# A change to a kernel

A Trainium2 kernel in raw Bass. Each change is traced through the code before it is run; then its result is given, and at the end why.

## The inputs

From the reference program:

~~~python
D_MODEL = 1024
BATCH = 1
SEQ = 256
DEPTH = 1
HEAD_DIM = 64
N_HEADS_MOBA = 8
N_HEADS_RWKV = 8
W_MOBA = N_HEADS_MOBA * HEAD_DIM
W_RWKV = N_HEADS_RWKV * HEAD_DIM
MOBA_BLOCK = 256
MOBA_TOPK = 3
Q_CHUNK = 32
NUM_BUCKETS = 32
MAX_DISTANCE = 1024
D_FF = 2816
DECAY_LORA = 64
AAA_LORA = 64
GATE_LORA = 160
RMS_EPS = 1e-6
GN_EPS = HEAD_DIM * 1e-5
IN_COLS = 3 * W_MOBA + 3 * W_RWKV + 2 * D_MODEL
kernel_name = "hybrid_moba_rwkv7_macaron"
_drawn_inputs = setup_inputs
def setup_inputs(seed: int = 0) -> dict:
    key = jax.random.key(seed)
    ks = iter(jax.random.split(key, 48))
    L, D = DEPTH, D_MODEL
    nrm = lambda shape, s: s * jax.random.normal(next(ks), shape, jnp.float32)
    uni = lambda shape, lo, hi: jax.random.uniform(next(ks), shape, jnp.float32, lo, hi)
    return {
        "x": jax.random.normal(next(ks), (BATCH, SEQ, D), jnp.float32),
        "rel_bias": nrm((NUM_BUCKETS, N_HEADS_MOBA), 0.1),
        "norm_ffn1": 1.0 + nrm((L, D), 0.05),
        "ffn1_gate": _dense(next(ks), (L, D, D_FF), D),
        "ffn1_up": _dense(next(ks), (L, D, D_FF), D),
        "ffn1_down": _dense(next(ks), (L, D_FF, D), D_FF),
        "norm_mix": 1.0 + nrm((L, D), 0.05),
        "w_in": _dense(next(ks), (L, D, IN_COLS), D),
        "mix_rkv": uni((L, 3, W_RWKV), 0.0, 1.0),
        "mix_wag": uni((L, 3, D), 0.0, 1.0),
        "w_lora_a": _dense(next(ks), (L, D, DECAY_LORA), D),
        "w_lora_b": _dense(next(ks), (L, DECAY_LORA, W_RWKV), DECAY_LORA, 0.1),
        "w0": uni((L, W_RWKV), -6.5, -1.5),
        "a_lora_a": _dense(next(ks), (L, D, AAA_LORA), D),
        "a_lora_b": _dense(next(ks), (L, AAA_LORA, W_RWKV), AAA_LORA, 0.1),
        "a0": nrm((L, W_RWKV), 0.1),
        "g_lora_a": _dense(next(ks), (L, D, GATE_LORA), D),
        "g_lora_b": _dense(next(ks), (L, GATE_LORA, W_RWKV), GATE_LORA),
        "k_k": 0.85 + nrm((L, W_RWKV), 0.05),
        "k_a": 1.0 + nrm((L, W_RWKV), 0.05),
        "r_k": nrm((L, N_HEADS_RWKV, HEAD_DIM), 0.1),
        "ln_x_w": 1.0 + nrm((L, W_RWKV), 0.05),
        "ln_x_b": nrm((L, W_RWKV), 0.02),
        "proj_a": _dense(next(ks), (L, W_MOBA, D), W_MOBA),
        "proj_b": _dense(next(ks), (L, W_RWKV, D), W_RWKV),
        "w_out": _dense(next(ks), (L, D, D), D),
        "norm_ffn2": 1.0 + nrm((L, D), 0.05),
        "ffn2_gate": _dense(next(ks), (L, D, D_FF), D),
        "ffn2_up": _dense(next(ks), (L, D, D_FF), D),
        "ffn2_down": _dense(next(ks), (L, D_FF, D), D_FF),
        "norm_final": 1.0 + nrm((D,), 0.05),
    }
def setup_inputs(seed=0):
    import zlib
    import numpy as np
    out = dict(_drawn_inputs(seed))
    spreads = {}
    factors = {'rel_bias': 6.669,
     'w_lora_a': 8.0,
     'w_lora_b': 8.0,
     'a_lora_a': 4.762,
     'a_lora_b': 4.783,
     'a0': 4.563,
     'k_k': 5.559,
     'k_a': 3.994,
     'ln_x_w': 4.118,
     'ln_x_b': 8.0,
     'norm_ffn2': 2.935}
    for name, (base, spread) in spreads.items():
        noise = np.random.default_rng([zlib.crc32(name.encode()), seed]).standard_normal(out[name].shape)
        drawn = base * np.exp(spread * noise) if base else spread * noise
        out[name] = __import__('jax').numpy.asarray(drawn.astype(out[name].dtype))
    for name, factor in factors.items():
        out[name] = (out[name] * factor).astype(out[name].dtype)
    return out
~~~

## The kernel

This version passes the check below. Parts that the changes do not touch are left out, as marked.

~~~python
from contextlib import ExitStack
import concourse.bass as bass
from concourse import mybir
import numpy as np
F32 = mybir.dt.float32
F32R = mybir.dt.float32r
ALU = mybir.AluOpType
ACT = mybir.ActivationFunctionType
P = 128
T = 256
D = 1024
KD = D // P
# ... lines 13 to 15 left out
H = 8
HD = 64
WM = H * HD
HT = WM // P
# ... lines 20 to 22 left out
NB, MAXD = 32, 1024
# ... lines 24 to 40 left out
VECS = {}
# ... lines 42 to 44 left out
    VECS[_name] = (sum(c for _, c in VECS.values()), _cols)
NVEC = sum(c for _, c in VECS.values())
# ... lines 47 to 49 left out
C_SUI, C_EPS = len(CONSTS) * P, len(CONSTS) * P + HD
C_HOT = C_EPS + 2
C_NEG = C_HOT + 384
C_ALL = C_NEG + 384
def shape_constants():
# ... lines 55 to 69 left out
    c[:, C_SUI:C_SUI + HD] = i % HD == np.arange(HD)[None, :]
# ... lines 71 to 73 left out
    exact = NB // 2
    large = exact + (np.log(np.maximum(n, exact).astype(np.float32) / np.float32(exact))
                     / np.float32(np.log(MAXD / exact)) * np.float32(NB - exact)).astype(np.int32)
    bucket = np.where(n < exact, n, np.minimum(large, NB - 1))
    c[:NB, C_HOT:C_HOT + 384] = np.arange(NB)[:, None] == bucket[None, :]
    c[:H, C_NEG:C_NEG + 384] = np.where(dist < 0, NEG, 0.0)[None, :]
    return c
SIGNALS = """
x_in0 x_in1 vec_in ident_in const_in gain1_in gain1_T gain1_ready vecT x_T x_loaded vec_ready
# ... lines 83 to 85 left out
bias_row bias_row_sb bias_out bias_in bias_flip bias_ready
lora_in pads_zero h_diff xw_ready xa_ready xg_ready
# ... lines 88 to 94 stand in the diff
pair_done pair_ready n_ready g2_ready t2_done
u_done iu_ready level_done t2_ready inv_ready invT_ready
# ... lines 97 to 101 left out
def trunk(nc, A, consts, out):
    bias_dram = nc.dram_tensor("bias_rows", (H, 384), F32, kind="Internal").ap()
    with ExitStack() as ctx:
        def sb(name, shape, dt=F32, scope=ctx):
            return scope.enter_context(nc.sbuf_tensor(name, shape, dt))
        sg = {n: ctx.enter_context(nc.semaphore(n)) for n in SIGNALS}
        w_landed = [ctx.enter_context(nc.semaphore(f"w_landed{i}")) for i in range(2)]
        bank = [ctx.enter_context(nc.psum_tensor(f"bank{i}", [P, 512], F32)) for i in range(8)]
# ... lines 110 to 113 left out
        cst = sb("cst", [P, C_ALL])
        vec = sb("vec", [P, NVEC])
# ... lines 116 to 120 left out
        def mat(name):
            return cst[:, CCOL[name]:CCOL[name] + P]
        ident, flip = mat("ident"), mat("flip")
# ... lines 124 to 126 left out
        with ExitStack() as sc:
# ... lines 128 to 136 left out
            vec_rows = sb("vec_rows", [NVEC, P], scope=sc)
            rel = sb("rel", [NB, H], scope=sc)
        with ExitStack() as mix:
            def mb(name, shape, dt=F32, scope=mix):
                return sb(name, shape, dt, scope)
# ... lines 142 to 147 left out
            kkn = mb("kkn", [P, HT, T])
            tmp = mb("tmp", [P, HT, T])
            aa = mb("aa", [P, HT, T])
            AR = mb("AR", [P, 2, HT, T])
            kt = mb("kt", [P, HT, T])
            gg = mb("gg", [P, HT, T])
# ... lines 154 to 159 stand in the diff
            xa0, xa1 = gates[:, 0:KD], gates[:, KD:2 * KD]
            diff = AR[:, :, :, :].rearrange("p a j t -> p (a j) t")
# ... lines 162 to 164 left out
            with ExitStack() as sc:
# ... lines 166 to 173 left out
                with ExitStack() as sc2:
                    laB = mb("laB", [AL, 2 * WM], scope=sc2)[:, 0:WM]
                    lgA = mb("lgA", [P, KD, GL], scope=sc2)
                flat = aa[:].rearrange("p j t -> p (j t)")
                lwA = flat[:, 0:KD * DL].rearrange("p (c n) -> p c n", c=KD)
                laA = flat[:, KD * DL:2 * KD * DL].rearrange("p (c n) -> p c n", c=KD)
                lwB = run[:].rearrange("p a b -> p (a b)")[0:DL, 0:WM]
                flat = gg[:].rearrange("p j t -> p (j t)")
                lgB0, lgB1 = flat[:, 0:WM], flat[0:GL - P, WM:2 * WM]
# ... lines 183 to 185 left out
            with ExitStack() as sc:
                bias_w = mb("bias_w", [P, H, T], scope=sc)
# ... lines 188 to 190 left out
                stat = mb("stat", [P, H, 8], scope=sc)
            with ExitStack() as sc:
                vt = mb("vt", [P, 2, WM], scope=sc)
                bct = mb("bct", [P, 2, WM], scope=sc)
                kct = mb("kct", [P, 2, WM], scope=sc)
                NR = mb("NR", [P, H, 2, P], scope=sc)
                KK = mb("KK", [P, H, 2, P], scope=sc)
                G = mb("G", [P, H, P], scope=sc)
                TT = mb("TT", [P, H, P], scope=sc)
                IU = mb("IU", [P, H, P], scope=sc)
                phi = mb("phi", [P, 2, 2, HT, C], scope=sc)
                state = mb("state", [P, NCH, HT, C], scope=sc)
                AX = mb("AX", [P, 2, H, P], scope=sc)
                gs = mb("gs", [P, 2 * H], scope=sc)
                gx = mb("gx", [P, HT, P], scope=sc)
                AS = IU
            with ExitStack() as sc:
# ... lines 208 to 210 left out
                mg = mb("mg", [P, KD, T], scope=sc)
                mhi = mb("mhi", [P, KD, T], F32R, scope=sc)
# ... lines 213 to 219 stand in the diff
                  A["ffn2_gate"][0].rearrange("(c p) f -> p c f", p=P)]
        up_w = [A["ffn1_up"][0].rearrange("(c p) f -> p c f", p=P),
# ... lines 222 to 230 left out
        def vector_rows(engine, name, signal):
            (at, cols), src = VECS[name], A[name]
            flat = {1: "d -> d", 2: "l d -> (l d)", 3: "l a d -> (l a d)"}[len(src.shape)]
            src = (src if len(src.shape) == 1 else src.rearrange(flat)).rearrange("(c p) -> c p", p=P)
            engine.dma_start(vec_rows[at:at + cols, :], src).then_inc(signal, 16)
        block = ctx.enter_context(nc.Block())
        @block.sync
        def _(sp):
            def load(n, half, slot, src, kts=KD, first=0):
                if not isinstance(n, int) or n >= 2:
                    sp.wait_ge(sg["lo_ready"], n - 1)
                sp.dma_start(raw[slot][:, first:first + kts], src).then_inc(w_landed[slot], 16)
            xs = A["x"][0].rearrange("(j p) d -> p j d", p=P)
            sp.dma_start(cst[:, 0:P], consts[:, 0:P]).then_inc(sg["ident_in"], 16)
            for half in range(2):
                ds = slice(half * D // 2, (half + 1) * D // 2)
                sp.dma_start(x_tok[:, :, ds], xs[:, :, ds]).then_inc(sg[f"x_in{half}"], 16)
            for f, base, down in FFN:
                load(base, base // 2, 0, gate_w[f][:, :, 0:W])
                if f == 0:
                    sp.dma_start(cst[:, P:C_ALL], consts[:, P:C_ALL]).then_inc(sg["const_in"], 16)
                load(base + 1, base // 2, 1, up_w[f][:, :, 0:W])
                if f == 0:
                    for name in list(VECS)[1:]:
                        vector_rows(sp, name, sg["vec_in"])
                    sp.dma_start(rel[:], A["rel_bias"]).then_inc(sg["vec_in"], 16)
# ... lines 257 to 296 left out
        def _(pool):
# ... lines 298 to 304 left out
                        nc.gpsimd.tensor_tensor(sqsum[:], pair, pair, ALU.mult).then_inc(sg["sq_sum"], 1)
# ... lines 306 to 309 left out
                        nc.gpsimd.tensor_tensor(sqsum[:], sqsum[:], sq[:], ALU.add).then_inc(sg["sq_sum"], 1)
# ... lines 311 to 331 left out
            def mixed(which, dst, signal):
# ... lines 333 to 336 left out
                nc.gpsimd.tensor_tensor(dst, dst, h_m[:, :, 1:T + 1], ALU.add).then_inc(signal, 1)
# ... lines 338 to 342 left out
            pool.dma_start(bias_w[:], bass.AP(bias_dram.tensor, 0, [[1, P], [384, H], [1, T]])).then_inc(sg["bias_in"], 16)
# ... lines 344 to 346 left out
        def _(act):
            def hi(n, half, slot, kts=KD):
                act.wait_ge(w_landed[slot], 16 * half)
# ... lines 350 to 354 left out
            def rms_root(q, cols=slice(0, T + 2)):
                act.wait_ge(sg["mean_sq"], q + 1)
                nc.scalar.activation(rstd[:, cols], bank[4][:, cols], ACT.Sqrt,
                                     bias=cst[:, C_EPS:C_EPS + 1]).then_inc(sg["rms_ready"], 1)
            def h_hi(q, j, src, dst):
                act.wait_ge(sg["gained"], q * KD + 2 * j + 2)
                nc.scalar.activation(dst[:, 2 * j:2 * j + 2], src[:, 2 * j:2 * j + 2],
                                     ACT.Copy).then_inc(sg["hhi_ready"], 1)
            def ffn(f, base, down):
                extra = EXTRA2 if f else 0
                g0 = NG * f
                def body(i, nexts):
# ... lines 367 to 369 left out
                    nexts[1]()
                    act.wait_ge(sg["hid_prod"], i + (g0 + 1))
# ... lines 372 to 378 stand in the diff
                body(NG - 1, [lambda s=s: hi(down + s, down // 2 + 1 + extra, s) for s in range(2)])
                for s in range(NDOWN):
# ... lines 381 to 388 left out
            vector_rows(act, "norm_ffn1", sg["gain1_in"])
            hi_at(0)
# ... lines 391 to 396 stand in the diff
            def attend(i):
                if 1 <= i <= H:
                    act.wait_ge(sg["pt_done"], i)
                    if i >= 3:
                        act.wait_ge(sg["pv_done"], i - 2)
                    nc.scalar.activation(pt[:, (i - 1) % 2], bank[2 + (i - 1) % 2][:, 0:3 * P],
                                         ACT.Copy).then_inc(sg["pt_ready"], 1)
                if i < H:
                    act.wait_ge(sg["negmax"], i + 1)
                    for q, (lo_, hi_) in enumerate(((0, 2 * P), (2 * P, 3 * P))):
                        nc.scalar.activation(lg[:, i % 2, lo_:hi_], lg[:, i % 2, lo_:hi_], ACT.Exp,
                                             bias=stat[:, i, 2 + q:3 + q],
                                             accum_out=stat[:, i, 4 + q:5 + q]).then_inc(sg["exp_done"], 1)
                if i >= 2 and i % 2 == 1:
                    act.wait_ge(sg["pv_done"], i - 1)
                    j = (i - 3) // 2
                    nc.scalar.activation(yahi[:, j], bank[4 + j % 2][:, 0:T], ACT.Copy).then_inc(sg["ya_hi"], 1)
            n = N_RKV
            rms_root(1)
# ... lines 416 to 422 left out
            for j in range(HT):
                nc.scalar.activation(tmp[:, j], bank[6 + j // 2][:, (j % 2) * T:(j % 2 + 1) * T], ACT.Sigmoid,
                                     bias=v("w0", j)).then_inc(sg["sig_w"], 1)
            act.wait_ge(sg["a_done"], 1)
            for j in range(HT):
                nc.scalar.activation(aa[:, j], bank[2 + j // 2][:, (j % 2) * T:(j % 2 + 1) * T], ACT.Sigmoid,
                                     bias=v("a0", j)).then_inc(sg["a_ready"], 1)
            act.wait_ge(sg["sig_w"], HT)
            nc.scalar.activation(dec[:, :, 1:C + 1], tmp[:].rearrange("p j (q c) -> p (j q) c", c=C), ACT.Exp,
                                 scale=-EXP_HALF).then_inc(sg["decay_ready"], 1)
            act.wait_ge(sg["pads_zero"], 5)
            nc.scalar.activation(idec[:, :, 1:C + 1], tmp[:].rearrange("p j (q c) -> p (j q) c", c=C), ACT.Exp,
                                 scale=EXP_HALF).then_inc(sg["decay_ready"], 1)
            for c in range(6, 20):
                n = N_RKV + c
                hi_at(n + 2)
                if c == 7:
                    act.wait_ge(sg["kk_sq_in"], 1)
                    act.wait_ge(sg["decay_ready"], 2)
                    nc.scalar.activation(tmp[:], kkn[:], ACT.Square).then_inc(sg["kk_sq"], 1)
                if c == 8:
                    act.wait_ge(sg["tg_done"], 1)
# ... lines 445 to 464 stand in the diff
            for q in range(4):
                if q == 1:
                    attend(9)
                act.wait_ge(sg["vt_done"], 2 * q + 1)
                arr = (vt, None, bct, kct)[q]
                dst = AX[:, 0, :, 0:HD] if arr is None else arr[:, 0].rearrange("p (h n) -> p h n", n=HD)
                nc.scalar.activation(dst, bank[0][:].rearrange("p (h n) -> p h n", n=HD),
                                     ACT.Copy).then_inc(sg["vt_ready"], 1)
            def norm_square(J):
                ts = slice(J * P, (J + 1) * P)
                act.wait_ge(sg["gdiff"], J + 1)
                nc.scalar.activation(tmp[:, :, ts], yy[:, :, ts], ACT.Square).then_inc(sg["gsq"], 1)
            def norm_root(J):
                act.wait_ge(sg["gvar"], J + 1)
                nc.scalar.activation(gs[:, 0:H], bank[NORM_BANKS[J][1]][:, 0:H], ACT.Sqrt,
                                     bias=cst[:, C_EPS + 1:C_EPS + 2]).then_inc(sg["gstd"], 1)
# ... lines 481 to 524 left out
            for c in range(4):
                if c == 3:
                    h_hi(2, c, h_f, hhi_f)
# ... lines 528 to 533 stand in the diff
            act.wait_ge(sg["final_T"], 2)
            for g in range(2):
                nc.scalar.activation(out_tok[:, 1, g * 512:(g + 1) * 512], bank[FINAL[g][1]][:], ACT.Identity,
                                     scale=rstd[:, T + 1:T + 2]).then_inc(sg["final_copied_act"], 1)
        @block.vector
        def _(dve):
            chain = [0]
            def link(ins):
                chain[0] += 1
                ins.then_inc(sg["dve_chain"], 1)
                dve.wait_ge(sg["dve_chain"], chain[0])
            def lo(n, slot, kts=KD):
                dve.wait_ge(sg["hi_ready"], n + 1)
                nc.vector.tensor_tensor(wlo[slot][:, 0:kts], raw[slot][:, 0:kts],
                                        whi[slot][:, 0:kts].bitcast(F32), ALU.subtract).then_inc(sg["lo_ready"], 1)
            GAINS = ("norm_ffn1", "norm_mix", "norm_ffn2", "norm_final")
            def gain(q, j, dst):
                for m in range(2):
                    nc.vector.tensor_scalar(dst[:, 2 * j + m], x[:, 2 * j + m], v(GAINS[q], 2 * j + m), None,
                                            ALU.mult).then_inc(sg["gained"], 1)
            def h_lo(q, j, src, hh, hl):
# ... lines 555 to 557 left out
            def inverse_rms(q, cols=slice(0, T + 2)):
                dve.wait_ge(sg["rms_ready"], q + 1)
                nc.vector.reciprocal(rstd[:, cols], rstd[:, cols]).then_inc(sg["rstd_ready"], 1)
                dve.wait_ge(sg["rstd_ready"], q + 1)
            def ffn(f, base, down):
                g0 = NG * f
                def body(i, nexts):
# ... lines 565 to 580 left out
                    nc.vector.tensor_tensor(hid_lo[:, bass.ds(i * 2, 2)], prod[:],
                                            hid_hi[:, bass.ds(i * 2, 2)].bitcast(F32),
# ... lines 583 to 589 stand in the diff
                body(NG - 1, [lambda s=s: lo(down + s, s) for s in range(2)])
                q, hv = 2 * f + 1, (h_m1, h_f)[f]
                for s in range(NDOWN):
# ... lines 593 to 595 left out
                    if s + 2 < NDOWN or f == 0:
                        lo(down + s + 2, s % 2, KS[(s + 2) % 3] if s + 2 < NDOWN else KD)
# ... lines 598 to 621 left out
            for j in range(4):
                gain(0, j, h_f)
# ... lines 624 to 633 stand in the diff
            inverse_rms(1)
            dve.wait_ge(sg["hlo_ready"], 8)
            nc.vector.tensor_tensor(h_m1, h_m1, rstd[:, 0:T].unsqueeze(1).to_broadcast([P, KD, T]),
                                    ALU.mult).then_inc(sg["h_ready"], 1)
            def take(c):
                dve.wait_ge(sg["multiplied"], N_RKV + c + 1)
                src = bank[c % 2][:].rearrange("p (m t) -> p m t", m=2)
                if c in (10, 11):
                    for j in range(2):
                        last = nc.vector.tensor_scalar(va[:, j, (c - 10) * W:(c - 9) * W], src[:, j],
                                                       rstd[:, T + j:T + j + 1], None, ALU.mult)
                elif c in (6, 7):
                    last = nc.vector.scalar_tensor_tensor(out=qk[:, 2 * (c - 6):2 * (c - 6) + 2], in0=src,
                                                          scalar=HD ** -0.5, in1=rstd2, op0=ALU.mult, op1=ALU.mult)
                else:
                    dst = (rkv[:, 2 * c:2 * c + 2, 1:T + 1] if c < 6 else qk[:, 2 * (c - 6):2 * (c - 6) + 2] if c < 10
                           else gates[:, 2 * (c - 12):2 * (c - 12) + 2])
                    last = nc.vector.tensor_tensor(dst, src, rstd2, ALU.mult)
                last.then_inc(sg["mix_taken"], 1)
            def shift_mix(which, dst, chunk):
                dve.wait_ge(sg["mix_taken"], chunk)
                src = rkv[:, which * HT:(which + 1) * HT]
                link(nc.vector.tensor_tensor(kt[:], src[:, :, 0:T], src[:, :, 1:T + 1], ALU.subtract))
                for j in range(HT):
                    last = nc.vector.scalar_tensor_tensor(out=dst[:, j], in0=kt[:, j], scalar=v("mix_rkv", which * HT + j),
# ... lines 659 to 668 stand in the diff
                s = bank[6 + i % 2]
                nc.vector.tensor_tensor(lg[:, i % 2, 0:2 * P], s[:, 0:2 * P], bias[:, i, 0:2 * P],
# ... lines 671 to 676 left out
                link(nc.vector.reduce_max(stat[:, i, 1:2], lg[:, i % 2, 2 * P:3 * P], mybir.AxisListType.X))
                nc.vector.tensor_scalar(stat[:, i, 2:4], stat[:, i, 0:2], -1.0, None,
                                        ALU.mult).then_inc(sg["negmax"], 1)
            def probabilities(i):
                if i < H:
                    dve.wait_ge(sg["exp_done"], 2 * i + 2)
                    link(nc.vector.reciprocal(stat[:, i, 6:8], stat[:, i, 4:6]))
# ... lines 684 to 692 left out
            for c in range(20):
# ... lines 694 to 706 left out
                if c == 3:
# ... lines 708 to 710 left out
                    last.then_inc(sg["kk_sq_in"], 1)
                if c == 5:
                    shift_mix(2, vv, 6)
                if c == 6:
# ... lines 715 to 720 left out
                    link(nc.vector.tensor_tensor_scan(dec[:].rearrange("p a b -> p (a b)"),
# ... lines 722 to 725 left out
                    for j in range(HT):
                        last = nc.vector.tensor_scalar(kt[:, j], aa[:, j], 1.0, v("k_a", j), ALU.subtract, ALU.mult)
                    link(last)
                    link(nc.vector.scalar_tensor_tensor(out=k[:], in0=kt[:], scalar=1.0, in1=k[:],
                                                        op0=ALU.add, op1=ALU.mult))
                if c == 7:
                    nc.vector.tensor_tensor(view(kt), view(k), inv_run, ALU.mult)
                    dve.wait_ge(sg["xg_ready"], KD + 1)
                    link(nc.vector.tensor_tensor(AR[:, 1].rearrange("p j (q c) -> p (j q) c", c=C), view(r), run_t,
                                                 ALU.mult))
                    nc.vector.tensor_tensor(dpc, cst[:, C_SUI:C_SUI + C].unsqueeze(1).to_broadcast([P, HT * NCH, C]),
                                            run_end.to_broadcast([P, HT * NCH, C]), ALU.mult).then_inc(sg["ab_ready"], 1)
                if c == 8:
                    for j in range(HT):
# ... lines 740 to 764 stand in the diff
                    nc.vector.tensor_tensor(view(kc), view(kt), run_end.to_broadcast([P, HT * NCH, C]),
                                            ALU.mult).then_inc(sg["kc_ready"], 1)
                if c == 15:
                    dve.wait_ge(sg["bonus_done"], 2)
                    for j in range(HT):
                        last = nc.vector.tensor_scalar(k[:, j], k[:, j], v("ln_x_b", j), None, ALU.add)
                    last.then_inc(sg["bonus_done"], 1)
                if c >= 11:
                    probabilities(c - 11)
            for q in range(4):
# ... lines 775 to 780 left out
                dst = AX[:, 1, :, 0:HD] if arr is None else arr[:, 1].rearrange("p (h n) -> p h n", n=HD)
                nc.vector.tensor_copy(dst, bank[1][:].rearrange("p (h n) -> p h n", n=HD)).then_inc(sg["tok_ready"], 1)
            eye4 = ident.unsqueeze(1).to_broadcast([P, 4, P])
# ... lines 784 to 789 left out
            def norm_scale(J):
                dve.wait_ge(sg["gstd"], J + 1)
                link(nc.vector.reciprocal(gs[:, H:2 * H], gs[:, 0:H]))
                nc.vector.tensor_copy(gx[:].rearrange("p j (a n) -> p (j a) n", a=2),
                                      gs[:, H:2 * H].unsqueeze(2).to_broadcast([P, H, HD])).then_inc(sg["gscale"], 1)
            def norm_apply(J):
# ... lines 796 to 799 left out
                dve.wait_ge(sg["bonus_done"], 3)
# ... lines 801 to 804 left out
                dve.wait_ge(sg["g_ready"], 2)
                nc.vector.tensor_tensor(kt[:, :, ts], yy[:, :, ts], gg[:, :, ts], ALU.mult).then_inc(sg["yb_ready"], 1)
            for J in range(2):
                def mask(name, n):
                    return mat(name).unsqueeze(1).to_broadcast([P, n, P])
                for q in range(8):
                    dve.wait_ge(sg["pair_done"], 8 * J + q + 1)
                    par, pos, dst = q % 2, q // 2 % 2, (NR, KK)[q // 4]
                    heads = dst[:, 4 * pos + par:4 * pos + par + 3:2]
                    src = bank[2 + q % 4][:].rearrange("p (h a t) -> p h a t", h=2, a=2)
# ... lines 815 to 852 left out
                for c in range(2):
                    src = bank[6 + c][:].rearrange("p (a j n) -> p a j n", a=2, j=HT)
# ... lines 855 to 885 left out
            for c in range(4):
# ... lines 887 to 889 left out
                link(nc.vector.tensor_tensor(mg[:, 2 * c:2 * c + 2], gates[:, KD + 2 * c:KD + 2 * c + 2],
                                             bank2(2 * (c % 2) + 1), ALU.mult))
                nc.vector.tensor_tensor(mg[:, 2 * c:2 * c + 2], mg[:, 2 * c:2 * c + 2], pa[:, c % 2],
                                        ALU.add).then_inc(sg["merged"], 1)
                if c < 3:
                    lo(N_PROJ + c + 2, c % 2)
# ... lines 896 to 898 left out
                if c == 3:
                    lo(N_PROJ + c + 2, c % 2)
            for c in range(4):
                dve.wait_ge(sg["multiplied"], N_OUT + c + 1)
                nc.vector.tensor_tensor(x[:, 2 * c:2 * c + 2], x[:, 2 * c:2 * c + 2], bank2(4 + c % 2),
# ... lines 904 to 906 left out
                if c == 3:
                    h_lo(2, c, h_f, hhi_f, hlo_f)
# ... lines 909 to 914 stand in the diff
            for g in range(2):
                nc.vector.tensor_scalar(out_tok[:, 0, g * 512:(g + 1) * 512], bank[FINAL[g][0]][:],
                                        rstd[:, T:T + 1], None, ALU.mult).then_inc(sg["final_copied"], 1)
        @block.tensor
        def _(pe):
            mm = nc.tensor.matmul
            def part(dst, lhsT, rhs, start=False):
                return mm(dst, lhsT, rhs, start=start, stop=True, skip_group_check=True)
            def three(dst, slot, k_, cols, xh, xl, start, stop):
                mm(dst, whi[slot][:, k_, cols], xl, start=start, stop=False)
                mm(dst, wlo[slot][:, k_, cols], xh, start=False, stop=False)
                return mm(dst, whi[slot][:, k_, cols], xh, start=False, stop=stop)
            def mean_square(q, cols=True):
                pe.wait_ge(sg["sq_sum"], 4 * q + 4)
                if cols:
                    for a in range(2):
                        part(bank[4][:, 0:T], mat("mean_d"), sqsum[:, a], a == 0)
                for j in range(2):
                    for a in range(2):
                        last = part(bank[4][:, T + j:T + j + 1], sqsum[:, a, j * P:(j + 1) * P],
                                    mat("mean_d")[:, 0:1], not cols and a + j == 0)
                last.then_inc(sg["mean_sq"], 1)
            def columns(dst, slot, hh, hl, q=None, ks=range(KD)):
                for m in range(2):
                    if q is not None and m == 1:
                        mean_square(q)
                    for c in ks:
                        if q is not None and m == 0 and c % 2 == 0:
                            pe.wait_ge(sg["hlo_ready"], 4 * q + c // 2 + 1)
                        last = three(dst[:, m * T:(m + 1) * T], slot, c, slice(m * P, (m + 1) * P),
                                     hh[:, c], hl[:, c], c == ks[0], c == ks[-1])
                return last
            def ffn(f, base, down, q):
                g0 = NG * f
                def chunk(i, s, q_=None):
                    pe.wait_ge(sg["lo_ready"], 2 * i + (base + 1 + s))
                    if not isinstance(i, int) or i + g0 > 0:
# ... lines 952 to 957 stand in the diff
                    chunk(i, 1)
                with pe.Fori(0, D // W // 2) as jp:
                    for t in range(6):
                        part_, s, half = t % 3, t % 2, t // 3
# ... lines 962 to 964 left out
                        for m in range(2):
                            if part_ == 0:
                                pe.wait_ge((sg["x_ffn_even"], sg["x_ffn_odd"])[m], 2 * jp + (f * (D // W) + half + 1))
# ... lines 968 to 975 left out
            for q in range(4):
                pe.wait_ge(sg[f"x_in{q // 2}"], 16)
                for c in range(2):
                    for j in range(2):
                        last = nc.tensor.transpose(bank[q][:, c * T + j * P:c * T + (j + 1) * P],
                                                   x_tok[:, j, (2 * q + c) * P:(2 * q + c + 1) * P], ident)
# ... lines 982 to 992 stand in the diff
                pe.wait_ge(sg["lo_ready"], N_RKV + c + 1)
                if not isinstance(c, int) or c >= 2:
# ... lines 995 to 1001 left out
            def lora_in(dst, w, xs, rows):
                for c in range(KD):
                    last = mm(dst, w[:, c, rows], xs[:, c], start=c == 0, stop=c == KD - 1)
# ... lines 1005 to 1011 left out
            for j in range(HT):
                last = part(bank[6 + j // 2][:, (j % 2) * T:(j % 2 + 1) * T], lwB[:, j * P:(j + 1) * P], tws[:],
# ... lines 1014 to 1016 left out
            for j in range(HT):
                last = part(bank[2 + j // 2][:, (j % 2) * T:(j % 2 + 1) * T], laB[:, j * P:(j + 1) * P], tas[:],
                            True)
            last.then_inc(sg["a_done"], 1)
            product(6, 0)
            product(7, 1)
# ... lines 1023 to 1050 stand in the diff
                    part(bank[6 + i % 2][:, 0:2 * P], qk[bs, j, P:2 * P], qk[bs, HT + j], True)
                    part(bank[6 + i % 2][:, 2 * P:3 * P], qk[bs, j, 0:P], qk[bs, HT + j, 0:P])\
                        .then_inc(sg["s_done"], 1)
                if 1 <= i <= H:
                    h = i - 1
                    pe.wait_ge(sg["prob_ready"], 2 * (h + 1))
                    if h >= 2:
                        pe.wait_ge(sg["pt_ready"], h - 1)
                    b = bank[2 + h % 2]
                    nc.tensor.transpose(b[:, 0:P], lg[:, h % 2, 2 * P:3 * P], ident)
                    nc.tensor.transpose(b[:, P:2 * P], lg[:, h % 2, 0:P], ident)
                    nc.tensor.transpose(b[:, 2 * P:3 * P], lg[:, h % 2, P:2 * P], ident).then_inc(sg["pt_done"], 1)
                if i >= 2:
                    h = i - 2
# ... lines 1065 to 1071 stand in the diff
                    part(bank[4 + j % 2][bs, 0:T], va[:, 0, h * HD:(h + 1) * HD], pt[:, h % 2, 0:T], True)
                    part(bank[4 + j % 2][bs, P:T], va[:, 1, h * HD:(h + 1) * HD], pt[:, h % 2, T:3 * P])\
                        .then_inc(sg["pv_done"], 1)
            for c in range(10, 12):
                pe.wait_ge(sg["lo_ready"], N_RKV + c + 1)
                pe.wait_ge(sg["mix_taken"], c - 1)
                for j in range(2):
                    ts = slice(j * P, (j + 1) * P)
                    dst = bank[c % 2][:, j * T:(j + 1) * T]
                    for k_ in range(KD):
                        mm(dst, hlo_m[:, k_, ts], whi[c % 2][:, k_], start=k_ == 0, stop=False)
                        mm(dst, hhi_m[:, k_, ts], wlo[c % 2][:, k_], start=False, stop=False)
# ... lines 1084 to 1098 stand in the diff
            pe.wait_ge(sg["kc_ready"], 2)
            for q in range(4):
                if q == 1:
                    attend(9)
                for J in range(2):
# ... lines 1104 to 1107 left out
                    for j in range(HT):
                        src = (vv[:, j], AR[:, 0, j], bc[:, j], kc[:, j])[q]
                        last = nc.tensor.transpose(bank[J][:, j * P:(j + 1) * P], src[:, J * P:(J + 1) * P], ident)
                    last.then_inc(sg["vt_done"], 1)
            def norm_mean(J):
                pe.wait_ge(sg["y_ready"], 2 * J + 2)
                mm(bank[NORM_BANKS[J][0]][:], mat("head_mean"), yy[:, :, J * P:(J + 1) * P], start=True,
                   stop=True).then_inc(sg["gmean"], 1)
            def norm_var(J):
                pe.wait_ge(sg["gsq"], J + 1)
                for j in range(HT):
                    last = part(bank[NORM_BANKS[J][1]][:, 2 * j:2 * j + 2], tmp[:, j, J * P:(J + 1) * P],
                                mat("head_mean")[:, 0:P:HD], j == 0)
# ... lines 1121 to 1127 left out
            for J in range(2):
# ... lines 1129 to 1204 left out
                for h in range(H):
                    j, bs, hc = h // 2, slice(64 * (h % 2), 64 * (h % 2) + 64), slice(h * HD, (h + 1) * HD)
                    dst = bank[h % 2][bs, j * P:(j + 1) * P]
# ... lines 1208 to 1297 left out
~~~

## The check

Each version is built for the chip and then run in the instruction-level simulator with its race detector on. The run must end, and the outputs must be finite and agree with the reference within bounds. A version can fail by a data race, a semaphore race, a deadlock, NaN or inf, wrong values, a read of memory that it has not written, or a refusal by the build. The simulator fills memory that was never written with NaN and refuses most reads of bytes that still belong to an earlier tile.

## Change 1, to the kernel above

~~~diff
--- before.py
+++ after.py
@@ -88,7 +88,7 @@
 mix_taken gate_sigmoid
 tw_done ta_done tg_done tw_ready ta_ready tg_ready
 z_done a_done g_done sig_w a_ready g_ready decay_ready scan_inputs
-dve_chain kk_sq_in kk_sq kk_ss kk_norm rkk_ready rkk_sum bonus_done
+dve_chain kk_sq_in kk_sq kk_ss kk_norm kk_inv kk_spread kk_scaled rkk_ready rkk_sum rk_wide rk_spread bonus_done
 ab_ready v_ready kc_ready
 s_done logits negmax exp_done prob_ready pt_done pt_ready pv_done ya_hi ya_lo
 vt_done vt_ready tok_done tok_ready
@@ -154,6 +154,7 @@
             gates = mb("gates", [P, 2 * KD, T])
             yahi = mb("yahi", [P, HT, T], F32R)
             yalo = mb("yalo", [P, HT, T], F32R)
+            ks = mb("ks", [P, 32])
             inv_run = dec[:, :, 1:C + 1]
             dpc = one[:, :, 0:C]
             bc, kc = kkn, tmp
@@ -213,7 +214,6 @@
                 mlo = mb("mlo", [P, KD, T], F32R, scope=sc)
         h_m1 = h_m[:, :, 1:T + 1]
         NORM_BANKS = ((0, 1), (4, 5))
-        FLIP = (2, 3, 6, 7)
         FINAL = ((0, 1), (5, 6))
         yy = r
         gate_w = [A["ffn1_gate"][0].rearrange("(c p) f -> p c f", p=P),
@@ -372,7 +372,6 @@
                     nc.scalar.activation(hid_hi[:, bass.ds(i * 2, 2)], prod[:], ACT.Copy).then_inc(sg["hid_hi"], 1)
                 def nexts(i):
                     return [lambda s=s: hi(2 * i + (base + 2 + s), i + (base // 2 + 2 + extra), s) for s in range(2)]
-                rms_root(2 * f)
                 body(0, nexts(0))
                 with act.Fori(1, NG - 1) as i:
                     body(i, nexts(i))
@@ -391,6 +390,7 @@
             for j in range(4):
                 h_hi(0, j, h_f, hhi_f)
             hi_at(1)
+            rms_root(0)
             act.wait_ge(sg["vecT"], 1)
             nc.scalar.activation(vec[:, KD:NVEC], bank[5][:, KD:NVEC], ACT.Copy).then_inc(sg["vec_ready"], 1)
             ffn(0, N_FFN1, N_DOWN1)
@@ -445,20 +445,18 @@
                     nc.scalar.activation(tg0[:], bank[4][:, 0:T], ACT.Sigmoid).then_inc(sg["tg_ready"], 1)
                     nc.scalar.activation(tg1[:], bank[5][0:GL - P, 0:T], ACT.Sigmoid).then_inc(sg["tg_ready"], 1)
                     act.wait_ge(sg["kk_ss"], 1)
-                    for j in range(2):
-                        nc.scalar.activation(tmp[:, 2 * j:2 * j + 2],
-                                             bank[2 + j][:].rearrange("p (m t) -> p m t", m=2),
-                                             ACT.Sqrt).then_inc(sg["kk_norm"], 1)
+                    nc.scalar.activation(ks[:, 0:16], bank[2][:, 0:16], ACT.Sqrt).then_inc(sg["kk_norm"], 1)
                 if c == 10:
                     act.wait_ge(sg["g_done"], 1)
                     for j in range(2):
                         nc.scalar.activation(gg[:, 2 * j:2 * j + 2],
                                              bank[4 + j][:].rearrange("p (m t) -> p m t", m=2),
                                              ACT.Copy).then_inc(sg["g_ready"], 1)
-                    act.wait_ge(sg["bias_flip"], 1)
-                    for q in range(4):
+                if c in (10, 11):
+                    act.wait_ge(sg["bias_flip"], c - 9)
+                    for q in range(2 * (c - 10), 2 * (c - 10) + 2):
                         nc.scalar.activation(bias[:, 2 * q:2 * q + 2],
-                                             bank[FLIP[q]][:].rearrange("p (h t) -> p h t", h=2),
+                                             bank[4 + q % 2][:].rearrange("p (h t) -> p h t", h=2),
                                              ACT.Copy).then_inc(sg["bias_ready"], 1)
                 if c >= 11:
                     attend(c - 11)
@@ -528,6 +526,7 @@
                 hi_at(N_OUT + c + 2)
                 if c < 3:
                     h_hi(2, c, h_f, hhi_f)
+            rms_root(2)
             ffn(1, N_FFN2, N_DOWN2)
             rms_root(3, slice(T, T + 2))
             act.wait_ge(sg["rstd_ready"], 4)
@@ -583,7 +582,6 @@
                                             ALU.subtract).then_inc(sg["hid_lo"], 1)
                 def nexts(i):
                     return [lambda s=s: lo(2 * i + (base + 2 + s), s) for s in range(2)]
-                inverse_rms(2 * f)
                 body(0, nexts(0))
                 with dve.Fori(1, NG - 1) as i:
                     body(i, nexts(i))
@@ -624,10 +622,11 @@
             lo(0, 0)
             for j in range(4):
                 h_lo(0, j, h_f, hhi_f, hlo_f)
+            lo(1, 1)
+            inverse_rms(0)
             dve.wait_ge(sg["bias_row"], 1)
             nc.vector.tensor_tensor(bias_sb[:], bank[6][0:H, 0:384], cst[0:H, C_NEG:C_NEG + 384],
                                     ALU.add).then_inc(sg["bias_row_sb"], 1)
-            lo(1, 1)
             dve.wait_ge(sg["vec_ready"], 1)
             ffn(0, N_FFN1, N_DOWN1)
             link(nc.vector.memset(h_m[:, :, 0:1], 0.0))
@@ -659,10 +658,10 @@
                                                           in1=src[:, j, 1:T + 1], op0=ALU.mult, op1=ALU.add)
                 link(last)
             view = lambda t: t[:].rearrange("p j (q c) -> p (j q) c", c=C)
+            wide = lambda t: t[:].rearrange("p j (q c) -> p (j q) c", c=HD)
             bank2 = lambda i: bank[i][:].rearrange("p (m t) -> p m t", m=2)
             def logits(i):
-                if i == 0:
-                    dve.wait_ge(sg["bias_ready"], 4)
+                dve.wait_ge(sg["bias_ready"], i // 2 + 1)
                 dve.wait_ge(sg["s_done"], i + 1)
                 if i >= 2:
                     dve.wait_ge(sg["pt_done"], i - 1)
@@ -740,25 +739,33 @@
                         last = nc.vector.scalar_tensor_tensor(out=r[:, j], in0=r[:, j], scalar=v("r_k", j), in1=k[:, j],
                                                               op0=ALU.mult, op1=ALU.mult)
                     last.then_inc(sg["rkk_ready"], 1)
+                if c == 9:
+                    dve.wait_ge(sg["kk_norm"], 1)
+                    link(nc.vector.tensor_scalar(ks[:, 0:16], ks[:, 0:16], 1e-12, None, ALU.max))
+                    link(nc.vector.reciprocal(ks[:, 16:32], ks[:, 0:16]))
+                    nc.vector.tensor_copy(wide(tmp), ks[:, 16:32].unsqueeze(2).to_broadcast([P, 16, HD]))\
+                        .then_inc(sg["kk_inv"], 1)
+                    dve.wait_ge(sg["rkk_sum"], 1)
+                    nc.vector.tensor_copy(wide(r), bank[6][:, 0:16].unsqueeze(2).to_broadcast([P, 16, HD]))\
+                        .then_inc(sg["rk_wide"], 1)
                 if c == 10:
-                    dve.wait_ge(sg["rkk_sum"], 1)
+                    dve.wait_ge(sg["kk_spread"], 1)
+                    for j in range(2):
+                        nc.vector.tensor_tensor(kkn[:, 2 * j:2 * j + 2], kkn[:, 2 * j:2 * j + 2], bank2(2 + j),
+                                                ALU.mult).then_inc(sg["kk_scaled"], 1)
+                    dve.wait_ge(sg["rk_spread"], 1)
                     for j in range(2):
                         nc.vector.tensor_tensor(k[:, 2 * j:2 * j + 2], vv[:, 2 * j:2 * j + 2], bank2(6 + j),
                                                 ALU.mult).then_inc(sg["bonus_done"], 1)
-                if c in (9, 10):
-                    half = tmp[:, 2 * (c - 9):2 * (c - 9) + 2]
-                    dve.wait_ge(sg["kk_norm"], c - 8)
-                    link(nc.vector.tensor_scalar(half, half, 1e-12, None, ALU.max))
-                    link(nc.vector.reciprocal(half, half))
+                if c == 11:
+                    dve.wait_ge(sg["kk_scaled"], 2)
+                    link(nc.vector.tensor_tensor(aa[:], kkn[:], aa[:], ALU.mult))
                 if c == 12:
-                    link(nc.vector.tensor_tensor(kkn[:], kkn[:], tmp[:], ALU.mult))
-                    link(nc.vector.tensor_tensor(aa[:], kkn[:], aa[:], ALU.mult))
-                if c == 13:
                     link(nc.vector.tensor_tensor(view(aa), view(aa), inv_run, ALU.mult))
                     nc.vector.scalar_tensor_tensor(out=AR[:, 0].rearrange("p j (q c) -> p (j q) c", c=C),
                                                    in0=view(kkn), scalar=-1.0, in1=run_before,
                                                    op0=ALU.mult, op1=ALU.mult).then_inc(sg["ab_ready"], 1)
-                if c == 14:
+                if c == 13:
                     dve.wait_ge(sg["ab_ready"], 2)
                     nc.vector.tensor_tensor(view(bc), view(aa), run_end.to_broadcast([P, HT * NCH, C]),
                                             ALU.mult).then_inc(sg["kc_ready"], 1)
@@ -909,6 +916,7 @@
                 lo(N_OUT + c + 2, c % 2)
                 if c < 3:
                     h_lo(2, c, h_f, hhi_f, hlo_f)
+            inverse_rms(2)
             ffn(1, N_FFN2, N_DOWN2)
             inverse_rms(3, slice(T, T + 2))
             dve.wait_ge(sg["final_T"], 2)
@@ -952,6 +960,11 @@
                         pe.wait_ge((sg["gate_taken"], sg["up_taken"])[s], i + g0)
                     columns(bank[s], s, hhi_f, hlo_f, q_).then_inc(sg["multiplied"], 1)
                 chunk(0, 0, q)
+                if f == 0:
+                    pe.wait_ge(sg["vec_in"], 16 * len(VECS))
+                    nc.tensor.transpose(bank[5][:, 0:NVEC], vec_rows[:], ident[0:NVEC, 0:NVEC]).then_inc(sg["vecT"], 1)
+                    mm(bank[6][0:H, 0:384], rel[:], cst[0:NB, C_HOT:C_HOT + 384], start=True, stop=True)\
+                        .then_inc(sg["bias_row"], 1)
                 chunk(0, 1)
                 with pe.Fori(1, NG) as i:
                     chunk(i, 0)
@@ -982,11 +995,7 @@
                 last.then_inc(sg["x_T"], 1)
             pe.wait_ge(sg["gain1_in"], 16)
             nc.tensor.transpose(bank[7][:, 0:KD], vec_rows[0:KD], ident[0:KD, 0:KD]).then_inc(sg["gain1_T"], 1)
-            pe.wait_ge(sg["vec_in"], 16 * len(VECS))
-            nc.tensor.transpose(bank[5][:, 0:NVEC], vec_rows[:], ident[0:NVEC, 0:NVEC]).then_inc(sg["vecT"], 1)
             pe.wait_ge(sg["const_in"], 16)
-            mm(bank[6][0:H, 0:384], rel[:], cst[0:NB, C_HOT:C_HOT + 384], start=True, stop=True)\
-                .then_inc(sg["bias_row"], 1)
             pe.wait_ge(sg["x_loaded"], 4)
             ffn(0, N_FFN1, N_DOWN1, 0)
             def product(c, s, q=None):
@@ -1023,28 +1032,39 @@
             pe.wait_ge(sg["xg_ready"], KD + 1)
             lora_in(bank[4][:, 0:T], lgA, xa0, slice(0, P))
             lora_in(bank[5][0:GL - P, 0:T], lgA, xa0, slice(P, GL)).then_inc(sg["tg_done"], 1)
+            def head_sums(dst, src):
+                for J in range(2):
+                    for j in range(HT):
+                        last = part(dst[:, J * H + 2 * j:J * H + 2 * j + 2], src[:, j, J * P:(J + 1) * P],
+                                    mat("head_sum")[:, 0:P:HD], J + j == 0)
+                return last
+            def spread(b, src):
+                flat = src[:].rearrange("p j t -> p (j t)")
+                for J in range(2):
+                    for j in range(HT):
+                        last = nc.tensor.transpose(bank[b + j // 2][:, (j % 2) * T + J * P:(j % 2) * T + (J + 1) * P],
+                                                   flat[:, J * WM + j * P:J * WM + (j + 1) * P], ident)
+                return last
             product(8, 0)
             pe.wait_ge(sg["kk_sq"], 1)
             pe.wait_ge(sg["a_ready"], HT)
-            for j in range(2):
-                last = mm(bank[2 + j][:], mat("head_sum"), tmp[:, 2 * j:2 * j + 2], start=True, stop=True)
-            last.then_inc(sg["kk_ss"], 1)
+            head_sums(bank[2], tmp).then_inc(sg["kk_ss"], 1)
             product(9, 1)
+            pe.wait_ge(sg["rkk_ready"], 1)
+            head_sums(bank[6], r).then_inc(sg["rkk_sum"], 1)
             pe.wait_ge(sg["tg_ready"], 2)
             for j in range(HT):
                 dst = bank[4 + j // 2][:, (j % 2) * T:(j % 2 + 1) * T]
                 mm(dst, lgB0[:, j * P:(j + 1) * P], tg0[:], start=True, stop=False)
                 last = mm(dst, lgB1[:, j * P:(j + 1) * P], tg1[:], start=False, stop=True)
             last.then_inc(sg["g_done"], 1)
-            pe.wait_ge(sg["rkk_ready"], 1)
-            for j in range(2):
-                last = mm(bank[6 + j][:], mat("head_sum"), r[:, 2 * j:2 * j + 2], start=True, stop=True)
-            last.then_inc(sg["rkk_sum"], 1)
+            pe.wait_ge(sg["kk_inv"], 1)
+            spread(2, tmp).then_inc(sg["kk_spread"], 1)
             def attend(i):
                 if i < H:
                     j, bs = i // 2, slice(64 * (i % 2), 64 * (i % 2) + 64)
                     if i == 0:
-                        pe.wait_ge(sg["bias_ready"], 4)
+                        pe.wait_ge(sg["bonus_done"], 2)
                         pe.wait_ge(sg["mix_taken"], 10)
                     if i >= 2:
                         pe.wait_ge(sg["logits"], 2 * (i - 1))
@@ -1065,7 +1085,7 @@
                     j, bs = h // 2, slice(64 * (h % 2), 64 * (h % 2) + 64)
                     if h == 0:
                         pe.wait_ge(sg["mix_taken"], 12)
-                        pe.wait_ge(sg["g_ready"], 2)
+                        pe.wait_ge(sg["bias_ready"], 4)
                     pe.wait_ge(sg["pt_ready"], h + 1)
                     if j >= 2:
                         pe.wait_ge(sg["ya_lo"], j - 1)
@@ -1084,15 +1104,17 @@
                         last = mm(dst, hhi_m[:, k_, ts], whi[c % 2][:, k_], start=False, stop=k_ == KD - 1)
                 last.then_inc(sg["multiplied"], 1)
                 if c == 10:
-                    pe.wait_ge(sg["bias_in"], 16)
-                    pe.wait_ge(sg["kk_norm"], 2)
-                    for q in range(4):
-                        if q == 2:
-                            pe.wait_ge(sg["bonus_done"], 2)
-                        last = mm(bank[FLIP[q]][:], flip, bias_w[:, 2 * q:2 * q + 2], start=True, stop=True)
-                    last.then_inc(sg["bias_flip"], 1)
+                    pe.wait_ge(sg["rk_wide"], 1)
+                    spread(6, r).then_inc(sg["rk_spread"], 1)
+                pe.wait_ge(sg["bias_in"], 16)
+                if c == 10:
+                    pe.wait_ge(sg["g_ready"], 2)
                 else:
-                    attend(0)
+                    pe.wait_ge(sg["bias_ready"], 2)
+                for q in range(2 * (c - 10), 2 * (c - 10) + 2):
+                    last = mm(bank[4 + q % 2][:], flip, bias_w[:, 2 * q:2 * q + 2], start=True, stop=True)
+                last.then_inc(sg["bias_flip"], 1)
+            attend(0)
             for c in range(12, 20):
                 product(c, c % 2)
                 attend(c - 11)
~~~

### Trace

1. Hunks in order.
 - SIGNALS: adds kk_inv, kk_spread, kk_scaled, rk_wide, rk_spread.
 - `ks` [P,32] fp32 in the mix scope, 128 bytes per partition; `FLIP` goes.
 - ACT: `rms_root(2 * f)` leaves `ffn` for places before each call. The square root reads `bank[2][:, 0:16]` into `ks`. Bias copies are split over c=10 and c=11, from banks 4 and 5.
 - DVE: `inverse_rms` leaves `ffn`; `lo(1, 1)` moves earlier; logits wait per head pair; the norm and bonus chain moves over c=9 to c=13.
 - PE: vecT and bias_row move behind `chunk(0, 0, q)`; `head_sums` and `spread` are new; flips go to banks 4 and 5; `attend(0)` follows the c=10..11 loop.

2. Start of FFN1: can ACT's early `rms_root(0)` starve PE? It waits mean_sq 1, given inside PE `chunk(0,0,0)` at m=1. That chunk needs lo_ready 1 and hlo_ready 1..4, which DVE gives by `lo(0, 0)` and four `h_lo`. They need ACT's `hi_at(0)` and `h_hi`, all before the wait. `mean_d` is covered by the kept `const_in` wait. DVE then runs `lo(1, 1)`, which needs ACT's `hi_at(1)`, issued before `rms_root(0)`. No cycle appears.

3. vecT and bias_row now follow chunk(0,0). vec_in must reach 16*len(VECS): `list(VECS)[1:]` gives len-1 loads and `rel` one more, so the sum matches, and SP issues them after loads 0 and 1, which carry no lo_ready wait. Banks: chunk uses 0, mean_square 4, vecT 5, bias_row 6. ACT reading bank 4 during vecT is a different bank. ACT's vec copy and DVE's `bias_sb` still wait vecT and bias_row. Both engines enter `ffn(0)` after vec_ready, so `vec_rows` is read before the hidden-layer work starts. Whether an unseen Pool DMA reuses `vec_rows` early lies in left-out lines; nothing printed shows it.

4. `head_sums(bank[2], tmp)`: stationary `tmp[:, j, J*128:(J+1)*128]`, moving columns 0 and 64 of head_sum, output [128 tokens, 2] at column J*8+2j. J=0,j=0 writes 0:2, J=0,j=3 writes 6:8, J=1,j=3 writes 14:16. Does only one start suffice? By the Trainium skill's PSUM page, first_mm clears the bits of the bank over the written quadrants, and a later matmul overwrites where the bit is clear; the eight column pairs are disjoint. It closes. Bank 2 was last read by ACT for `aa`; PE waits a_ready HT.

5. Layout: `wide(tmp)` has 16 groups of 64, group g = J*8+h, at flat g*64. `spread` transposes flat J*512+j*128, i.e. heads 2j and 2j+1 of token half J, to `bank[b + j // 2]` at (j%2)*256+J*128. For J=1,j=3 that is flat 896:1024 to bank b+1 columns 384:512. The result is features 3*128.. by tokens 128.., the layout of `bank2`. Per-head values replicated over 64 features agree with the old head_sum product.

6. kk chain. kk_sq orders PE's read of `tmp`; kk_ss goes to ACT, kk_norm to DVE. Could DVE overwrite `tmp` while PE reads it? kk_norm follows kk_ss, so no. Both `ks` steps are linked. kk_inv releases `spread(2, tmp)`, after ACT's bank 2 read; bank 3 was freed by a_ready. DVE at c=10 waits kk_spread, multiplies `kkn` twice (kk_scaled 2), and c=11 waits 2 before reading. `kc = tmp` is written at c=13, behind kk_spread; `bc = kkn` behind ab_ready 2, whose increments are c=7 and c=12.

7. rk chain. `head_sums(bank[6], r)` waits rkk_ready from c=8. Are banks 6 and 7 free of the sigmoid reads? PE already waited kk_sq, which ACT issues after waiting sig_w HT through the decay steps. DVE waits rkk_sum before overwriting `r`, reads bank 6 into it and signals rk_wide; PE spreads into 6 and 7 after it. DVE's wait rk_spread precedes `k` and bonus_done 1, 2; c=15 makes 3, as `norm_apply` expects. `view(r)` already merges (j q), so `r` is contiguous enough for the flat form.

8. Deadlock over c=8..11. PE before product 10 needs rkk_ready (DVE c=8), tg_ready 2 (ACT c=8), kk_inv (DVE c=9). DVE c=9 needs kk_norm, from ACT c=8 after kk_ss, and rkk_sum, both issued by PE beforehand. The preparation of weight 11 belongs to earlier trips and needs product 9 only. Product 10 then waits mix_taken 9, met by take(8). DVE c=10 waits product 10 and rk_spread, issued next by PE on rk_wide from c=9. No cycle.

9. Bias flips. PE c=10 waits g_ready 2, given by ACT c=10 before its bias_flip 1 wait; flips q=0,1 fill banks 4,5. PE c=11 waits bias_ready 2 before refilling; ACT c=11 waits bias_flip 2 and copies q=2,3. Counts end at 2 and 4. `logits(i)` waits i//2+1: i=0 and 1 need 1, i=7 needs 4, matching `bias[:, 2q:2q+2]`. The first PV into bank 4 waits bias_ready 4, so no reader remains there.

10. Attention banks. `attend(0)` writes bank 6 after bonus_done 2, so DVE has left 6 and 7. `attend(1)` transposes into bank 2 behind prob_ready 2; `probabilities(0)` is issued at c=11 after the kk_scaled 2 wait, so the kk reads of banks 2 and 3 have ended. The call of `logits(0)` lies in left-out lines, likely at c=11.

11. Second FFN: `rms_root(2)` and `inverse_rms(2)` stand immediately before `ffn(1, ...)`, the same program point as before. New operands are legal: ACT and DVE read PSUM, PE alone writes it, and no Pool operand was added. 128 bytes and five semaphores are small.

12. Forecast: every new access has a closing wait. The riskiest is DVE's overwrite of `r` with `wide(r)`, closed by `dve.wait_ge(sg["rkk_sum"], 1)`, along with the reuse of banks 4 and 5, closed by `bias_ready`. The remaining doubt is unseen scope reuse of `vec_rows`. The version should pass.

Verdict before the run: it passes the check (chance of passing: 85 in 100).

### Result

The version passed the check.

## Why change 1 passed

A near version failed with a data race:

~~~text
RaceCondition: Single-core race (core 0)
READ(cst) without proper synchronization with prior op WRITE(cst) that updates const_in to 16, but this READ only waited on const_in >= 0. The prior op is SDMA packets on HWDGE queue of SP (qSPDynamicHW) engines 0,1,2,3,4,5,6,7,8,9,10,11,12,13,14,15 (#4 on engine 0).
Prior Instruction I-56 :  SP DMACopy out=[dt.float32@cst_set+128:[[2498, 128], [1, 2370]]] in=[dt.float32@in_consts_set+128:[[2498, 128], [1, 2370]]] queue=qSPDynamicHW mode=Copy oob_is_err=True cce_op=AluOpType.bypass single_packet=False ant_dge_precooked=True  update:S[const_in]+=16
[cut]
~~~

From that version to this one:

~~~diff
--- before.py
+++ after.py
@@ -964,5 +964,4 @@
                     pe.wait_ge(sg["vec_in"], 16 * len(VECS))
                     nc.tensor.transpose(bank[5][:, 0:NVEC], vec_rows[:], ident[0:NVEC, 0:NVEC]).then_inc(sg["vecT"], 1)
-                    pe.wait_ge(sg["const_in"], 16)
                     mm(bank[6][0:H, 0:384], rel[:], cst[0:NB, C_HOT:C_HOT + 384], start=True, stop=True)\
                         .then_inc(sg["bias_row"], 1)
@@ -997,4 +996,5 @@
             pe.wait_ge(sg["gain1_in"], 16)
             nc.tensor.transpose(bank[7][:, 0:KD], vec_rows[0:KD], ident[0:KD, 0:KD]).then_inc(sg["gain1_T"], 1)
+            pe.wait_ge(sg["const_in"], 16)
             pe.wait_ge(sg["x_loaded"], 4)
             ffn(0, N_FFN1, N_DOWN1, 0)
~~~

The place most easily broken is the order of the second constant load. SP fills `cst[:, P:C_ALL]` and raises `const_in` by 16. The change carries the `bias_row` matmul, the visible user of those constants, into `ffn`, behind `chunk(0, 0, q)`. `mean_square` stays inside that chunk and reads `mat("mean_d")` from `cst` first.

The passing version keeps `pe.wait_ge(sg["const_in"], 16)` in front of `ffn(0, N_FFN1, N_DOWN1, 0)`, so it covers `mean_d` and `C_HOT` alike. ACT's `C_EPS` read follows through `mean_sq`, and DVE's `C_NEG` read through `bias_row`.

The near version puts the wait directly before the `bias_row` matmul, after `chunk(0, 0, q)`. Its message names I-56, the write of `cst` from column 128, and a reader that had waited only `const_in >= 0`. The reading instruction is cut off; likely it is the `mean_d` matmul. The deciding rule is in the message: a read needs synchronization with the write, here by a wait on the semaphore its writer raises, made by the reading engine itself or by an engine whose later signal it waits for, as with `mean_sq` and `bias_row`. The Trainium skill's DMA page agrees that data has landed only at the full count.

The rearranged kk and bonus work also holds: `rkk_sum` guards the overwrite of `r`, `rk_wide` guards bank 6, `kk_spread` guards DVE's reads of banks 2 and 3, `kk_scaled` guards the read of `kkn` at c=11, and `bias_ready` guards the refill of banks 4 and 5.

On a chip. No chip run of this version is shown, and a pass in the simulator leaves that open.

The trace in hindsight. Step 2 decided it: "`mean_d` is covered by the kept `const_in` wait" is the line whose displacement broke the near version, though step 12 ranked the `r` overwrite and banks 4 and 5 as riskier. The counts hold on recomputation: `vec_in` 16*len(VECS), head-sum columns 0 to 16, last spread columns 384:512, bias counts 2 and 4, five new semaphores. Step 3's doubt about early reuse of `vec_rows` rested on left-out lines; the pass settles it for the simulator. Steps 8 and 10 also leaned on left-out lines, for the preparation of weight 11 and for where `logits(0)` is called. The pass shows no deadlock and no reported race there.

To carry over. When a matmul is moved later together with its setup, check whether the wait beside it also covers an earlier read of the same loaded buffer, here `mean_d` inside `chunk(0, 0, q)`, before letting the wait move too.
